# A change to a kernel

A Trainium2 kernel in Tile for eight cores. Each change is traced through the code before it is run; then its result is given, and at the end why.

## The inputs

From the reference program:

~~~python
D_MODEL = 1024
BATCH = 1
SEQ = 1024
DEPTH = 1
ATTN_W = D_MODEL // 2
N_ATTN_HEADS = 8
HEAD_DIM = ATTN_W // N_ATTN_HEADS
POOL_W = D_MODEL - ATTN_W
POOL_WINDOWS = (2, 4, 8, 16)
POOL_C = POOL_W // len(POOL_WINDOWS)
IN_COLS = 3 * ATTN_W + N_ATTN_HEADS + POOL_W
D_FF = 2816
CONV_W = 3
Q_BLOCK = 128
EPS = 1e-6
kernel_name = "hybrid_fox_pool_convffn_adaln"
_drawn_inputs = setup_float32
def setup_float32(seed: int = 0) -> dict:
    key = jax.random.key(0)
    ks = jax.random.split(key, 18)
    f32 = jnp.float32
    nrm = lambda k, shape, s: jax.random.normal(k, shape, f32) * s
    return {
        "x": nrm(ks[0], (BATCH, SEQ, D_MODEL), 1.0),
        "c": nrm(ks[1], (BATCH, D_MODEL), 1.0),
        "mod_w": nrm(ks[2], (DEPTH, D_MODEL, 6 * D_MODEL), 0.5 * D_MODEL ** -0.5),
        "mod_b": nrm(ks[3], (DEPTH, 6 * D_MODEL), 0.02),
        "norm1_g": 1.0 + nrm(ks[4], (DEPTH, D_MODEL), 0.02),
        "norm2_g": 1.0 + nrm(ks[5], (DEPTH, D_MODEL), 0.02),
        "w_in": nrm(ks[6], (DEPTH, D_MODEL, IN_COLS), D_MODEL ** -0.5),
        "b_f": jax.random.uniform(ks[7], (DEPTH, N_ATTN_HEADS), f32, 1.0, 6.0),
        "pool_w": nrm(ks[8], (DEPTH, len(POOL_WINDOWS), POOL_C, POOL_C), POOL_C ** -0.5),
        "pool_scale": 1.0 + nrm(ks[9], (DEPTH, POOL_W), 0.1),
        "w_out": nrm(ks[10], (DEPTH, ATTN_W + POOL_W, D_MODEL), (ATTN_W + POOL_W) ** -0.5),
        "ffn_up": nrm(ks[11], (DEPTH, D_MODEL, 2 * D_FF), D_MODEL ** -0.5),
        "ffn_conv_w": nrm(ks[12], (DEPTH, CONV_W, 2 * D_FF), CONV_W ** -0.5),
        "ffn_conv_b": nrm(ks[13], (DEPTH, 2 * D_FF), 0.02),
        "ffn_down": nrm(ks[14], (DEPTH, D_FF, D_MODEL), D_FF ** -0.5),
        "final_g": 1.0 + nrm(ks[15], (D_MODEL,), 0.02),
    }
def setup_float32(seed=0):
    import zlib
    import numpy as np
    out = dict(_drawn_inputs(seed))
    spreads = {}
    factors = {'norm1_g': 8.0, 'norm2_g': 8.0, 'pool_scale': 3.004, 'ffn_conv_b': 8.0, 'final_g': 2.855}
    for name, (base, spread) in spreads.items():
        noise = np.random.default_rng([zlib.crc32(name.encode()), seed]).standard_normal(out[name].shape)
        drawn = base * np.exp(spread * noise) if base else spread * noise
        out[name] = __import__('jax').numpy.asarray(drawn.astype(out[name].dtype))
    for name, factor in factors.items():
        out[name] = (out[name] * factor).astype(out[name].dtype)
    return out
def setup_inputs():
    return {k: jnp.asarray(v).astype(jnp.bfloat16) for k, v in setup_float32(0).items()}
~~~

## The kernel

This version passes the check below.

~~~python
import numpy as np
import ml_dtypes
from concourse import mybir
import concourse.bass as bass
from concourse.replica_groups import get_cc_xor_peer_info
BF = mybir.dt.bfloat16
F32 = mybir.dt.float32
A = mybir.AluOpType
AF = mybir.ActivationFunctionType
AX = mybir.AxisListType
G8 = [list(range(8))]
ALL = ("core_a", "core_b", "hbm")
NEG = -1.0e30
EPS = 1e-6
FT = ((0, 128), (128, 128), (256, 96))
def input_shard_spec():
    return {
        "w_out": (None, None, "core_a"),
        "ffn_down": (None, None, "core_a"),
        "final_g": ("core_a",),
    }
def _tables():
    k = np.arange(128)
    eye = np.eye(128, dtype=np.float32)
    sb = np.zeros((128, 384), np.float32)
    sb[:, 0:128] = eye
    sb[:, 128:256] = np.where(k[None, :] > k[:, None], NEG, 0.0)
    sb[:, 256:384] = np.where(k[:, None] > k[None, :], NEG, 0.0)
    sf = np.zeros((128, 384), np.float32)
    sf[:, 0:128] = eye
    sf[:, 128:256] = (k[:, None] <= k[None, :])
    sf[:, 256:384] = 1.0
    pb = np.zeros((8, 128, 272), np.float32)
    pf = np.zeros((8, 128, 10), np.float32)
    for r in range(8):
        w = (2, 4, 8, 16)[r // 2]
        d = k[None, :] - k[:, None]
        inside = (d >= 0) & (d < w)
        pb[r, :, 0:128] = inside / float(w) - eye
        pb[r, :, 128:256] = inside / np.minimum(k + 1, w)[None, :] - eye
        d2 = (k[None, :16] + 128) - k[:, None]
        pb[r, :, 256:272] = (d2 < w) / float(w)
        pf[r, :, 0] = 1.0 - r // 4
        pf[r, :, 1] = r // 4
        pf[r, :, 2 + r % 4] = 1.0
        pf[r, :, 6 + r % 4] = 1.0
    return sb.astype(ml_dtypes.bfloat16), sf, pb.astype(ml_dtypes.bfloat16), pf
def kernel(tc, ins, outs):
    nc = tc.nc
    ET = mybir.EngineType
    with tc.manual_schedule(engines={ET.PE, ET.Activation, ET.DVE, ET.SP, ET.Pool}):
        _body(tc, ins, outs)
def _body(tc, ins, outs):
    nc = tc.nc
    out = outs[0][0]
    n_sb, n_sf, n_pb, n_pf = _tables()
    t_sb = nc.inline_tensor(n_sb)
    t_sf = nc.inline_tensor(n_sf)
    t_pb = nc.inline_tensor(n_pb)
    t_pf = nc.inline_tensor(n_pf)
    SYNC = mybir.DependencyInfo(mybir.DependencyClass.Sync, mybir.DependencyReason.DATA)
    def after(later, earlier):
        tc.add_manual_dep(later.ins, earlier.ins.name, SYNC, reason="load order")
    x = ins["x"][0]
    mod_w = ins["mod_w"][0].rearrange("(k p) f -> p k f", p=128)
    w_in = ins["w_in"][0].rearrange("(k p) f -> p k f", p=128)
    w_out = ins["w_out"][0]
    up = ins["ffn_up"][0].rearrange("(k p) f -> p k f", p=128)
    dma = nc.sync.dma_start
    V, S, P, TE = nc.vector, nc.scalar, nc.gpsimd, nc.tensor
    from contextlib import ExitStack
    with ExitStack() as st:
        sb = st.enter_context(tc.sbuf_pool(name="sb", bufs=1))
        wk = st.enter_context(tc.sbuf_pool(name="wk", bufs=2))
        ps = st.enter_context(tc.psum_pool(name="ps", bufs=1))
        def mm_bank(shape=(128, 512), dtype=F32):
            return ps.tile(list(shape), dtype, name="mm", tag="mm", bufs=8)
        def T(name, shape, dtype=BF, tag=None):
            return sb.tile(list(shape), dtype, name=name, tag=tag or name)
        xn = T("xn", [128, 8, 1024], tag="b16a")
        xv = x.rearrange("(t p) f -> p t f", p=128)
        vec = T("vec", [29, 128])
        mbv = T("mbv", [2, 128])
        cst = T("cst", [128, 384])
        S.dma_start(out=vec[0:8, :], in_=ins["c"][:, :].rearrange("a (k p) -> (a k) p", p=128))
        S.dma_start(out=xn[:, 0, :], in_=xv[:, 0, :])
        S.dma_start(out=vec[8:16, :], in_=ins["norm1_g"][0:1, :].rearrange("a (k p) -> (a k) p", p=128))
        S.preload_act_table_set("natural_log_exp_and_others")
        dma(out=cst[:], in_=t_sb[:, :])
        pid = nc.sync.partition_id()
        mw1 = T("mw1", [128, 8, 256], tag="s4")
        for a in range(2):
            dma(out=mw1[:, 4 * a:4 * a + 4, :], in_=mod_w[:, 4 * a:4 * a + 4, bass.ds(pid * 256, 256)])
        mb = ins["mod_b"][0:1, :]
        dma(out=mbv[:], in_=mb[:, bass.ds(pid * 256, 256)].rearrange("a (k p) -> (a k) p", p=128))
        wvf = T("wvf", [128, 8, 65])
        wvs = T("wvs", [128, 8, 65])
        wus = T("wus", [128, 8, 64])
        wqk = T("wqk", [128, 8, 128])
        bf_b = T("bf_b", [128, 1])
        pwt = T("pwt", [128, 64])
        wug = T("wug", [128, 8, 128], tag="s2a")
        cfs = T("cfs", [128, 384], F32)
        dma(out=xn[:, 1, :], in_=xv[:, 1, :])
        dma(out=wvf[:, :, 0:64], in_=w_in[:, :, bass.ds(pid * 64 + 1024, 64)])
        dma(out=wvf[:, :, 64:65], in_=w_in[:, :, bass.ds(pid + 1536, 1)])
        dma(out=xn[:, 2, :], in_=xv[:, 2, :])
        gate0 = dma(out=xn[:, 3, :], in_=xv[:, 3, :])
        dma(out=bf_b[:], in_=ins["b_f"][0:1, bass.ds(pid, 1)].to_broadcast([128, 1]))
        dma(out=wqk[:, :, 0:64], in_=w_in[:, :, bass.ds(pid * 64, 64)])
        dma(out=wqk[:, :, 64:128], in_=w_in[:, :, bass.ds(pid * 64 + 512, 64)])
        dma(out=cfs[:], in_=t_sf[:, :])
        for t in range(4, 6):
            dma(out=xn[:, t, :], in_=xv[:, t, :])
        dma(out=wug[:], in_=w_in[:, :, bass.ds((pid // 2) * 128 + 1544, 128)])
        dma(out=pwt[:], in_=ins["pool_w"][0][bass.ds(pid // 2, 1), :, bass.ds((pid % 2) * 64, 64)].rearrange("a c d -> (a c) d"))
        for t in range(6, 8):
            dma(out=xn[:, t, :], in_=xv[:, t, :])
        dma(out=vec[24:28, :], in_=mb[:, bass.ds(pid * 512 + 2048, 512)].rearrange("a (k p) -> (a k) p", p=128))
        dma(out=vec[16:24, :], in_=ins["norm2_g"][0:1, :].rearrange("a (k p) -> (a k) p", p=128))
        for a in range(2):
            dma(out=vec[28:29, 64 * a:64 * a + 64], in_=ins["pool_scale"][0:1, bass.ds(pid * 64, 64)])
        cpb = T("cpb", [128, 272])
        dma(out=cpb[:], in_=t_pb[bass.ds(pid, 1), :, :].rearrange("a p f -> (a p) f"))
        cpf = T("cpf", [128, 10], F32)
        dma(out=cpf[:], in_=t_pf[bass.ds(pid, 1), :, :].rearrange("a p f -> (a p) f"))
        mw2 = T("mw2", [128, 8, 512], tag="b8")
        for a in range(2):
            dma(out=mw2[:, 4 * a:4 * a + 4, :], in_=mod_w[:, 4 * a:4 * a + 4, bass.ds(pid * 512 + 2048, 512)])
        wc = T("wc", [128, 8, 512])
        for a in range(2):
            dma(out=wc[64 * a:64 * a + 64, :, :], in_=w_out[512 * a:512 * a + 512, :].rearrange("(r p) f -> p r f", p=64))
        xo = T("xo", [128, 2, 512])
        rbp = pid % 4
        chp = pid // 4
        for h in range(2):
            dma(out=xo[:, h, :], in_=x[bass.ds(rbp * 128 + h * 512, 128), bass.ds(chp * 512, 512)])
        cwn = T("cwn", [8, 352])
        for gv in range(2):
            dma(out=cwn[3 * gv:3 * gv + 3, :], in_=ins["ffn_conv_w"][0][:, bass.ds(pid * 352 + gv * 2816, 352)])
            dma(out=cwn[6 + gv:7 + gv, :], in_=ins["ffn_conv_b"][0:1, bass.ds(pid * 352 + gv * 2816, 352)])
        wup = T("wup", [128, 8, 704])
        for a in range(4):
            for gv in range(2):
                dma(out=wup[:, 2 * a:2 * a + 2, gv * 352:(gv + 1) * 352],
                    in_=up[:, 2 * a:2 * a + 2, bass.ds(pid * 352 + gv * 2816, 352)])
        fgb = T("fgb", [128, 512])
        gate1 = dma(out=fgb[:], in_=ins["final_g"][:].unsqueeze(0).to_broadcast([128, 512]))
        wd = T("wd", [128, 3, 8, 512])
        dv = ins["ffn_down"][0].rearrange("(r c) f -> c r f", c=352)
        for i, (o, m) in enumerate(FT):
            for a in range(4):
                dma(out=wd[0:m, i, 2 * a:2 * a + 2, :], in_=dv[o:o + m, 2 * a:2 * a + 2, :])
        ident, maskS, maskT = cst[:, 0:128], cst[:, 128:256], cst[:, 256:384]
        identf, tri, onesf = cfs[:, 0:128], cfs[:, 128:256], cfs[:, 256:384]
        bandm, band0, bandh = cpb[:, 0:128], cpb[:, 128:256], cpb[:, 256:272]
        sel0, sel1, pmask = cpf[:, 0:1], cpf[:, 1:2], cpf[:, 2:10]
        mixg = [T(f"mixg{h}", [128, 8, 128]) for h in range(2)]
        m2g = T("m2g", [128, 8, 4], F32)
        x1g = [[T(f"x1g{h}{e}", [128, 8, 256]) for e in range(2)] for h in range(2)]
        sqg = [T(f"sqg{h}", [128, 8], F32) for h in range(2)]
        fg = [[T(f"fg{h}{i}", [128, 8, 128]) for i in range(3)] for h in range(2)]
        m1g = T("m1g", [128, 8, 2], F32)
        ygt = T("yg", [128, 2, 8, 258], F32, tag="yg")
        yg = [ygt[:, h] for h in range(2)]
        dsts = [ygt, m1g, m2g, *mixg, *x1g[0], *x1g[1], *sqg, *fg[0], *fg[1]]
        block = tc.collective(replica_groups=G8, shared_outs=[d[:] for d in dsts], sems=16)
        zz = T("zz", [128, 512])
        V.memset(zz[:], 0.0)
        cc = block.__enter__()
        s_m1, s_m2, s_mix0, s_mix1, s_x0, s_x1, s_q0, s_q1, s_y0, s_y1, *s_f = cc.sems
        late = {}
        ones_b = T("ones_b", [128, 1])
        V.memset(ones_b[:], 1.0)
        nhalf = T("nhalf", [128, 4], F32)
        P.memset(nhalf[:], -0.5)
        qa = T("qa", [128, 1024])
        ka = T("ka", [128, 1024])
        va = T("va", [128, 8, 130])
        ONE2 = 1.0 + 16256.0 / 8388608.0
        def fills():
            for t in (qa, ka):
                P.memset(t[64:128, :].bitcast(F32), 0.0)
            P.memset(qa[64:67, :].bitcast(F32), ONE2)
            P.memset(ka[96:98, :].bitcast(F32), ONE2)
            P.memset(va[:, :, 64:65], 1.0)
            P.memset(yg[0], 0.0)
        def gather(dst, src, sem, pattern="R p f -> S p R f"):
            inc = cc.remote_dma_broadcast_einops(dst, src, remote_sem=sem, repeat=pattern)
            cc.wait_inc(sem, inc, acquire=[dst])
        def a2a(dst, src, sem):
            inc = cc.remote_dma_broadcast_einops(dst, src, remote_sem=sem, rearrange="R p S f -> S p R f")
            cc.wait_inc(sem, inc, acquire=[dst])
        def mean_eps(dst, ssq):
            V.tensor_scalar(out=dst, in0=ssq, scalar1=1.0 / 1024.0, scalar2=EPS, op0=A.mult, op1=A.add)
        def warm(n):
            for _ in range(n):
                wp = mm_bank()
                TE.matmul(wp[:], zz[:, 0:128], zz[:], start=True, stop=True)
        warm(3)
        ctp = mm_bank([128, 8], BF)
        TE.transpose(ctp[:], vec[0:8, :], ident[0:8, 0:8])
        cs = T("cs", [128, 8], F32)
        V.tensor_copy(out=cs[:], in_=ctp[:])
        ce = T("ce", [128, 8], F32)
        S.activation(out=ce[:], in_=cs[:], func=AF.Exp, scale=-1.0)
        V.tensor_scalar(out=ce[:], in0=ce[:], scalar1=1.0, scalar2=None, op0=A.add)
        V.reciprocal(out=ce[:], in_=ce[:])
        V.tensor_tensor(out=cs[:], in0=cs[:], in1=ce[:], op=A.mult)
        cact = T("cact", [128, 8, 2])
        V.tensor_copy(out=cact[:, :, 0], in_=cs[:])
        V.tensor_tensor(out=cact[:, :, 1], in0=cs[:], in1=cact[:, :, 0], op=A.subtract)
        def matvec(name, w, n, bias):
            p = mm_bank([128, n, 2])
            for i in range(n):
                for k in range(8):
                    TE.matmul(p[:, i, :], w[:, k, i * 128:(i + 1) * 128], cact[:, k, :], start=(k == 0), stop=(k == 7))
            m = T(name, [128, n], F32)
            V.tensor_tensor(out=m[:], in0=p[:, :, 0], in1=bias, op=A.add)
            return m, V.tensor_tensor(out=m[:], in0=m[:], in1=p[:, :, 1], op=A.add)
        vecT = T("vecT", [128, 29], F32)
        xT = T("xT", [128, 8, 1024], tag="b16b")
        ssx = T("ssx", [128, 8], F32)
        rsx = T("rsx", [128, 8], F32)
        rhl = T("rhl", [128, 8, 2])
        rsb = T("rsb", [128, 1024], F32)
        def x_tmm(t):
            tp = mm_bank([128, 1024], BF)
            for k in range(8):
                TE.transpose(tp[:, k * 128:(k + 1) * 128], xn[:, t, k * 128:(k + 1) * 128], ident)
            return tp
        def x_tev(t, tp):
            dst = xT[:, :, t * 128:(t + 1) * 128]
            src = tp[:].rearrange("p (k f) -> p k f", k=8)
            if t % 2:
                V.tensor_copy(out=dst, in_=src)
            else:
                S.copy(out=dst, in_=src)
        def x_transpose(t):
            x_tev(t, x_tmm(t))
        def x_gram(t):
            x_gram_b(t, x_gram_a(t))
        def x_gram_a(t):
            gp = mm_bank([128, 128])
            for k in range(8):
                v = xT[:, k, t * 128:(t + 1) * 128]
                TE.matmul(gp[:], v, v, start=(k == 0), stop=(k == 7))
            return gp
        def x_gram_b(t, gp):
            junk = wk.tile([128, 128], BF, name="junk")
            V.scalar_tensor_tensor(out=junk[:], in0=gp[:], scalar=1.0, in1=ident, op0=A.mult, op1=A.mult, accum_out=ssx[:, t:t + 1])
        def x_rstd(h):
            b = slice(4 * h, 4 * h + 4)
            mean_eps(rsx[:, b], ssx[:, b])
            S.activation(out=rsx[:, b], in_=rsx[:, b], func=AF.Ln)
            S.activation(out=rsx[:, b], in_=rsx[:, b], func=AF.Exp, scale=-0.5)
        def x_rstd_b(h):
            b = slice(4 * h, 4 * h + 4)
            V.tensor_copy(out=rhl[:, b, 0], in_=rsx[:, b])
            V.tensor_tensor(out=rhl[:, b, 1], in0=rsx[:, b], in1=rhl[:, b, 0], op=A.subtract)
        def x_rbc(h):
            rp = mm_bank()
            for j in range(4):
                for c in range(2):
                    TE.matmul(rp[:, j * 128:(j + 1) * 128], rhl[:, 4 * h + j, c:c + 1].to_broadcast([128, 128]), ident, start=(c == 0), stop=(c == 1))
            S.copy(out=rsb[:, h * 512:(h + 1) * 512], in_=rp[:])
        wuT = T("wuT", [128, 8, 128], tag="s2b")
        def pool_weights():
            tp = mm_bank([128, 1024], BF)
            for k in range(8):
                TE.transpose(tp[:, k * 128:(k + 1) * 128], wug[:, k, :], ident)
            S.copy(out=wuT[:].rearrange("p k f -> p (k f)"), in_=tp[:])
        bu1 = T("bu1", [128, 2])
        bu = T("bu", [128, 64], F32)
        def pool_weights_b():
            bp = mm_bank([128, 1])
            for k in range(8):
                TE.matmul(bp[:], wuT_w(k), sh1[:, k:k + 1], start=(k == 0), stop=(k == 7))
            V.tensor_copy(out=bu1[:, 0:1], in_=bp[:])
            V.tensor_tensor(out=bu1[:, 1:2], in0=bp[:], in1=bu1[:, 0:1], op=A.subtract)
            up_ = mm_bank([128, 8, 64])
            for k in range(8):
                TE.matmul(up_[:, k, :], wuT[:, k, :], pwt[:], start=True, stop=True)
            V.tensor_tensor(out=wus[:], in0=up_[:], in1=a1[:].unsqueeze(2).to_broadcast([128, 8, 64]), op=A.mult)
            bq = mm_bank([128, 64])
            for c in range(2):
                TE.matmul(bq[:], bu1[:, c:c + 1].to_broadcast([128, 128]), pwt[:], start=(c == 0), stop=(c == 1))
            V.tensor_copy(out=bu[:], in_=bq[:])
        def wuT_w(k):
            return wug[:, k, :]
        a1 = T("a1", [128, 8], F32)
        sh1 = T("sh1", [128, 8])
        bqk = T("bqk", [128, 1], F32)
        bq8 = T("bq8", [64, 1], F32)
        bvf = T("bvf", [128, 65], F32)
        def scale_qk():
            bqp = mm_bank([128, 1])
            for k in range(8):
                TE.matmul(bqp[:], wqk[:, k, :], sh1[:, k:k + 1], start=(k == 0), stop=(k == 7))
            V.tensor_copy(out=bqk[:], in_=bqp[:])
            V.tensor_scalar(out=bq8[:], in0=bqk[0:64, :], scalar1=0.125, scalar2=None, op0=A.mult)
            for k in range(8):
                if k % 2:
                    S.mul(out=wqk[:, k, :], in_=wqk[:, k, :], mul=a1[:, k:k + 1])
                else:
                    V.tensor_scalar(out=wqk[:, k, :], in0=wqk[:, k, :], scalar1=a1[:, k:k + 1], scalar2=None, op0=A.mult)
        def scale_vf():
            V.tensor_tensor(out=wvs[:], in0=wvf[:], in1=a1[:].unsqueeze(2).to_broadcast([128, 8, 65]), op=A.mult)
            bvp = mm_bank([128, 65])
            for k in range(8):
                TE.matmul(bvp[:], sh1[:, k:k + 1].to_broadcast([128, 128]), wvf[:, k, :], start=(k == 0), stop=(k == 7))
            V.tensor_copy(out=bvf[:], in_=bvp[:])
            V.tensor_tensor(out=bvf[:, 64:65], in0=bvf[:, 64:65], in1=bf_b[:], op=A.add)
        zf = T("zf", [128, 8], F32)
        lf = T("lf", [128, 9], F32)
        pre = T("pre", [128, 8], F32)
        P.memset(lf[:, 0:1], 0.0)
        fs = T("fs", [128, 8, 3])
        def qk_mm(h):
            tok = slice(h * 512, (h + 1) * 512)
            qp = mm_bank()
            for k in range(8):
                TE.matmul(qp[:], wqk[:, k, :], xT[:, k, tok], start=(k == 0), stop=(k == 7))
            return qp
        def qk_evac(h, qp):
            tok = slice(h * 512, (h + 1) * 512)
            qt = wk.tile([128, 512], F32, name="qt", bufs=1)
            V.tensor_tensor(out=qt[:], in0=qp[:], in1=rsb[:, tok], op=A.mult)
            S.activation(out=qa[0:64, tok], in_=qt[0:64, :], func=AF.Identity, bias=bq8[:], scale=0.125)
            V.tensor_scalar(out=ka[0:64, tok], in0=qt[64:128, :], scalar1=bqk[64:128, :], scalar2=None, op0=A.add)
        def project(t, p, w):
            for k in range(8):
                TE.matmul(p[:, t % 4, :], xT[:, k, t * 128:(t + 1) * 128], w[:, k, :], start=(k == 0), stop=(k == 7))
        def scaled(h, p, name, n):
            z = wk.tile([128, 4, n], F32, name=name, tag="act", bufs=3)
            V.tensor_tensor(out=z[:], in0=p[:, :, 0:n], in1=rsx[:, 4 * h:4 * h + 4].unsqueeze(2).to_broadcast([128, 4, n]), op=A.mult)
            return z
        def vf_evac(h, p):
            b = slice(4 * h, 4 * h + 4)
            z = scaled(h, p, "zv", 65)
            V.tensor_tensor(out=zf[:, b], in0=z[:, :, 64], in1=bvf[:, 64:65].to_broadcast([128, 4]), op=A.add)
            P.tensor_tensor(out=va[:, b, 0:64], in0=z[:, :, 0:64], in1=bvf[:, 0:64].unsqueeze(1).to_broadcast([128, 4, 64]), op=A.add)
        def u_mm(h):
            p = mm_bank([128, 4, 64])
            for t in range(4 * h, 4 * h + 4):
                project(t, p, wus)
            return p
        def u_evac(h, p):
            b = slice(4 * h, 4 * h + 4)
            z = scaled(h, p, "zu", 64)
            P.tensor_tensor(out=va[:, b, 65:129], in0=z[:], in1=bu[:].unsqueeze(1).to_broadcast([128, 4, 64]), op=A.add)
        def forget_a(h):
            b = slice(4 * h, 4 * h + 4)
            mn = wk.tile([128, 4], F32, name="mn")
            na = wk.tile([128, 4], F32, name="na")
            S.activation(out=na[:], in_=zf[:, b], func=AF.Abs)
            V.tensor_scalar(out=mn[:], in0=zf[:, b], scalar1=0.0, scalar2=None, op0=A.min)
            S.activation(out=na[:], in_=na[:], func=AF.Exp, scale=-1.0)
            S.activation(out=na[:], in_=na[:], func=AF.Ln, bias=1.0)
            V.tensor_tensor(out=lf[:, 4 * h + 1:4 * h + 5], in0=mn[:], in1=na[:], op=A.subtract)
            n = 4 * h + 4
            V.tensor_tensor_scan(out=pre[:, 0:n], data0=onesf[:, 0:n], data1=lf[:, 0:n], initial=0.0, op0=A.mult, op1=A.add)
        def forget_b(h):
            b = slice(4 * h, 4 * h + 4)
            fp = mm_bank([128, 4])
            TE.matmul(fp[:], tri, lf[:, 4 * h + 1:4 * h + 5], start=True, stop=False)
            TE.matmul(fp[:], onesf, pre[:, b], start=False, stop=True)
            nf = wk.tile([128, 4], F32, name="nf")
            V.tensor_scalar(out=fs[:, b, 0], in0=fp[:], scalar1=-1.0, scalar2=None, op0=A.mult)
            V.scalar_tensor_tensor(out=nf[:], in0=fp[:], scalar=-1.0, in1=fs[:, b, 0], op0=A.mult, op1=A.subtract)
            V.tensor_copy(out=fs[:, b, 1], in_=nf[:])
            V.tensor_tensor(out=fs[:, b, 2], in0=nf[:], in1=fs[:, b, 1], op=A.subtract)
        def forget_c(h):
            tp = mm_bank()
            for j in range(4):
                TE.matmul(tp[64:67, j * 128:(j + 1) * 128], fs[:, 4 * h + j, :], ident, start=True, stop=True)
            S.copy(out=ka[64:67, h * 512:(h + 1) * 512], in_=tp[64:67, :])
        mix = [T(f"mix{h}", [128, 2, 512]) for h in range(2)]
        mneg = T("mneg", [128, 2, 8], F32)
        mhl = T("mhl", [128, 8, 2])
        pTs = [None, None]
        def pool_part(h):
            pp = mm_bank()
            for j in range(4):
                t = 4 * h + j
                TE.matmul(pp[64:128, j * 128:(j + 1) * 128], va[:, t, 65:129], band0 if t == 0 else bandm, start=True, stop=(t == 0))
                if t > 0:
                    TE.matmul(pp[64:128, j * 128:j * 128 + 16], va[:, t - 1, 65:129], bandh, start=False, stop=True)
            S.activation(out=mix[h][64:128, 0, :], in_=pp[64:128, :], func=AF.Identity, bias=0.0, scale=vecT[64:128, 28:29])
            P.tensor_copy(out=mix[h][64:128, 1, :], in_=mix[h][64:128, 0, :])
        def s_rows(i):
            n = (i + 1) * 128
            for c, c0 in enumerate(range(0, n, 512)):
                c1 = min(n, c0 + 512)
                sn = mm_bank()
                TE.matmul(sn[:, 0:c1 - c0], qa[0:67, i * 128:(i + 1) * 128], ka[0:67, c0:c1], start=True, stop=c1 != n)
                if c1 == n:
                    TE.matmul(sn[:, i * 128 - c0:n - c0], ident, maskS, start=False, stop=True)
                V.tensor_reduce(out=mneg[:, c, i:i + 1], in_=sn[:, 0:c1 - c0], axis=AX.X, op=A.max, negate=True)
        def s_max(h):
            hb = slice(4 * h, 4 * h + 4)
            if h:
                V.tensor_tensor(out=mneg[:, 0, hb], in0=mneg[:, 0, hb], in1=mneg[:, 1, hb], op=A.min)
            V.tensor_copy(out=mhl[:, hb, 0], in_=mneg[:, 0, hb])
            V.tensor_tensor(out=mhl[:, hb, 1], in0=mneg[:, 0, hb], in1=mhl[:, hb, 0], op=A.subtract)
        def s_max_t(h):
            tp = mm_bank()
            for j in range(4):
                TE.matmul(tp[96:98, j * 128:(j + 1) * 128], mhl[:, 4 * h + j, :], ident, start=True, stop=True)
            S.copy(out=qa[96:98, h * 512:(h + 1) * 512], in_=tp[96:98, :])
        def s_cols(h, j):
            if pTs[h] is None:
                pTs[h] = T(f"pT{h}", [128, 4 * h + 4, 512], tag=("pT0", "b8")[h])
            lo = max(j - 4 * h, 0) * 128
            sp = mm_bank()
            TE.matmul(sp[:, lo:512], ka[0:98, j * 128:(j + 1) * 128], qa[0:98, h * 512 + lo:(h + 1) * 512], start=True, stop=(j < 4 * h))
            if j >= 4 * h:
                TE.matmul(sp[:, lo:lo + 128], ident, maskT, start=False, stop=True)
            S.activation(out=pTs[h][:, j, lo:512], in_=sp[:, lo:512], func=AF.Exp)
        def attn_out(h):
            pv = mm_bank([128, 4, 65])
            for qi in range(4):
                for j in range(4 * h + qi + 1):
                    TE.matmul(pv[:, qi, :], pTs[h][:, j, qi * 128:(qi + 1) * 128], va[:, j, 0:65], start=(j == 0), stop=(j == 4 * h + qi))
            rc = wk.tile([128, 4, 1], F32, name="rc")
            V.reciprocal(out=rc[:], in_=pv[:, :, 64:65])
            at = wk.tile([128, 4, 64], BF, name="at")
            V.tensor_tensor(out=at[:], in0=pv[:, :, 0:64], in1=rc[:].to_broadcast([128, 4, 64]), op=A.mult)
            return at
        def attn_mix(h, at):
            tps = [mm_bank([64, 512], BF) for _ in range(2)]
            for tp2 in tps:
                for qi in range(4):
                    TE.transpose(tp2[:, qi * 128:(qi + 1) * 128], at[:, qi, :], ident)
            S.copy(out=mix[h][0:64, 1, :], in_=tps[0][:])
            V.tensor_copy(out=mix[h][0:64, 0, :], in_=tps[1][:])
            a2a(mixg[h][:], mix[h][:].rearrange("p c (r f) -> p (c r) f", r=4), (s_mix0, s_mix1)[h])
        m2v = m2g[:].rearrange("p r i -> p (r i)")
        g1 = T("g1", [128, 4], F32)
        g2 = T("g2", [128, 4], F32)
        g2hl = T("g2hl", [128, 4, 2])
        a2o = T("a2o", [128, 4], F32)
        a2 = T("a2", [128, 8], F32)
        sh2 = T("sh2", [128, 8])
        def pick(t, lo, hi):
            V.tensor_scalar(out=t[:], in0=lo, scalar1=sel0, scalar2=None, op0=A.mult)
            V.scalar_tensor_tensor(out=t[:], in0=hi, scalar=sel1, in1=t[:], op0=A.mult, op1=A.add)
        def mod2():
            pick(g1, m2v[:, 0:4], m2v[:, 4:8])
            V.scalar_tensor_tensor(out=a2[:], in0=m2v[:, 16:24], scalar=1.0, in1=vecT[:, 16:24], op0=A.add, op1=A.mult)
            pick(a2o, a2[:, 0:4], a2[:, 4:8])
            pick(g2, m2v[:, 24:28], m2v[:, 28:32])
            V.tensor_copy(out=sh2[:], in_=m2v[:, 8:16])
            V.tensor_copy(out=g2hl[:, :, 0], in_=g2[:])
            V.tensor_tensor(out=g2hl[:, :, 1], in0=g2[:], in1=g2hl[:, :, 0], op=A.subtract)
        def mod2_g2b():
            gp = mm_bank()
            g2b = late["g2b"] = T("g2b", [128, 512], F32, tag="s2a")
            for ct in range(4):
                for c in range(2):
                    TE.matmul(gp[:, ct * 128:(ct + 1) * 128], g2hl[:, ct, c:c + 1].to_broadcast([128, 128]), ident, start=(c == 0), stop=(c == 1))
            S.copy(out=g2b[:], in_=gp[:])
        def x_own():
            xoT = late["xoT"] = T("xoT", [128, 2, 4, 128], tag="s2b")
            for h in range(2):
                tp = mm_bank([128, 4, 128], BF)
                for ct in range(4):
                    TE.transpose(tp[:, ct, :], xo[:, h, ct * 128:(ct + 1) * 128], ident)
                S.copy(out=xoT[:, h, :, :], in_=tp[:])
        x1n = T("x1n", [128, 2, 512], F32, tag="s4")
        x1fs = [None, None]
        def mix_out(h):
            x1f = x1fs[h] = wk.tile([128, 4, 128], F32, name="x1f", bufs=2)
            x1b = wk.tile([128, 4, 128], BF, name="x1b", bufs=2)
            sq = wk.tile([128, 4, 128], BF, name="sq", bufs=2)
            for ct in range(4):
                op = mm_bank([128, 128])
                for r in range(8):
                    TE.matmul(op[:], wc[:, r, ct * 128:(ct + 1) * 128], mixg[h][:, r, :], start=(r == 0), stop=(r == 7))
                V.scalar_tensor_tensor(out=x1f[:, ct, :], in0=op[:], scalar=g1[:, ct:ct + 1], in1=late["xoT"][:, h, ct, :], op0=A.mult, op1=A.add)
                V.tensor_scalar(out=x1b[:, ct, :], in0=x1f[:, ct, :], scalar1=a2o[:, ct:ct + 1], scalar2=None, op0=A.mult)
                S.activation(out=sq[:, ct, :], in_=x1f[:, ct, :], func=AF.Square)
                if ct % 2:
                    e = ct // 2
                    sem = (s_x0, s_x1)[h]
                    inc = cc.remote_dma_broadcast_einops(x1g[h][e][:], x1b[:, 2 * e:2 * e + 2, :].rearrange("p c f -> p (c f)"), remote_sem=sem, repeat="R p f -> S p R f")
            cc.wait_inc(sem, 2 * inc, acquire=[t[:] for t in x1g[h]])
            sqs_[h] = sq
        sqs_ = [None, None]
        def mix_sq(h):
            sq = sqs_[h]
            sqp = mm_bank([128, 1])
            for ct in range(4):
                TE.matmul(sqp[:], sq[:, ct, :], ones_b[:], start=(ct == 0), stop=(ct == 3))
            sqs = wk.tile([128, 1], F32, name="sqs")
            V.tensor_copy(out=sqs[:], in_=sqp[:])
            gather(sqg[h][:].unsqueeze(2), sqs[:], (s_q0, s_q1)[h])
        def x1_nat(h):
            tp = mm_bank()
            for ct in range(4):
                TE.transpose(tp[:, ct * 128:(ct + 1) * 128], x1fs[h][:, ct, :], identf)
            S.copy(out=x1n[:, h, :], in_=tp[:])
        def ktile(h, k):
            return x1g[h][k % 4 // 2][:].rearrange("p (c r) (t f) -> p c t r f", c=2, t=2)[:, k // 4, k % 2]
        rbs = [None, None]
        def norm2_a(h):
            s4 = wk.tile([128, 4], F32, name="s4")
            V.tensor_tensor(out=s4[:], in0=sqg[h][:, 0:4], in1=sqg[h][:, 4:8], op=A.add)
            mean_eps(s4[:], s4[:])
            rb16 = rbs[h] = wk.tile([128, 4], BF, name="rb16")
            if h == 0:
                S.activation(out=s4[:], in_=s4[:], func=AF.Ln)
                S.activation(out=rb16[:], in_=s4[:], func=AF.Exp, scale=-0.5)
            else:
                P.tensor_tensor(out=s4[:], in0=s4[:], in1=nhalf[:], op=A.pow)
                V.tensor_copy(out=rb16[:], in_=s4[:])
        def norm2_b(h):
            rb16 = rbs[h]
            rp = mm_bank()
            for b in range(4):
                TE.matmul(rp[:, b * 128:(b + 1) * 128], rb16[:, b:b + 1].to_broadcast([128, 128]), ident, start=True, stop=True)
            rs = wk.tile([128, 512], BF, name="rs")
            S.copy(out=rs[:], in_=rp[:])
            for k in range(8):
                src = ktile(h, k)
                V.tensor_tensor(out=src, in0=src, in1=rs[:].rearrange("p (r f) -> p r f", r=4), op=A.mult)
        cwf = T("cwf", [128, 3, 8], F32)
        nb = T("nb", [128, 3, 2], F32)
        cbb = T("cbb", [128, 3, 2], F32)
        def ffn_consts():
            cp = mm_bank([128, 3, 8], BF)
            bp = mm_bank([128, 3, 2])
            for i, (o, m) in enumerate(FT):
                TE.transpose(cp[0:m, i, :], cwn[:, o:o + m], ident[0:8, 0:8])
            for i, (o, m) in enumerate(FT):
                for gv in range(2):
                    for k in range(8):
                        TE.matmul(bp[0:m, i, gv:gv + 1], wup[:, k, gv * 352 + o:gv * 352 + o + m], sh2[:, k:k + 1], start=(k == 0), stop=(k == 7))
            return cp, bp
        def ffn_consts_b(cp, bp):
            at_ = late["a"] = T("a", [128, 3, 2, 1026], tag="b16b")
            for sl, m in ((slice(0, 2), 128), (slice(2, 3), 96)):
                n = sl.stop - sl.start
                V.tensor_copy(out=cwf[0:m, sl, :], in_=cp[0:m, sl, :])
                V.tensor_scalar(out=nb[0:m, sl, :], in0=bp[0:m, sl, :], scalar1=-1.0, scalar2=None, op0=A.mult)
                V.tensor_reduce(out=cbb[0:m, sl, :], in_=cwf[0:m, sl, 0:6].rearrange("p i (g j) -> p i g j", g=2), axis=AX.X, op=A.add)
                V.tensor_tensor(out=cbb[0:m, sl, :], in0=cbb[0:m, sl, :], in1=bp[0:m, sl, :], op=A.mult)
                V.tensor_tensor(out=cbb[0:m, sl, :], in0=cbb[0:m, sl, :], in1=cwf[0:m, sl, 6:8], op=A.add)
                V.tensor_copy(out=at_[0:m, sl, :, 0:2], in_=nb[0:m, sl, :].unsqueeze(3).to_broadcast([m, n, 2, 2]))
        cvs = {}
        def up_mm(h, i, gv):
            o, m = FT[i]
            p = mm_bank()
            for k in range(8):
                TE.matmul(p[0:m, :], wup[:, k, gv * 352 + o:gv * 352 + o + m], ktile(h, k), start=(k == 0), stop=(k == 7))
            return p
        def up_conv(h, i, gv, p):
            o, m = FT[i]
            a = late["a"][:, i, gv, :]
            s = 2 + h * 512
            S.copy(out=a[0:m, s:s + 512], in_=p[0:m, :])
            t0 = wk.tile([128, 512], BF, name="t0")
            S.activation(out=t0[0:m, :], in_=p[0:m, :], func=AF.Identity, bias=cbb[0:m, i, gv:gv + 1], scale=cwf[0:m, i, 3 * gv + 2:3 * gv + 3])
            t1 = wk.tile([128, 512], BF, name="t1")
            V.scalar_tensor_tensor(out=t1[0:m, :], in0=a[0:m, s - 1:s + 511], scalar=cwf[0:m, i, 3 * gv + 1:3 * gv + 2], in1=t0[0:m, :], op0=A.mult, op1=A.add)
            t2 = wk.tile([128, 512], BF, name=f"t2{gv}")
            V.scalar_tensor_tensor(out=t2[0:m, :], in0=a[0:m, s - 2:s + 510], scalar=cwf[0:m, i, 3 * gv:3 * gv + 1], in1=t1[0:m, :], op0=A.mult, op1=A.add)
            cvs[gv] = t2
        def up_act(h, i):
            o, m = FT[i]
            th = wk.tile([128, 512], BF, name="th")
            S.activation(out=th[0:m, :], in_=cvs[0][0:m, :], func=AF.Silu)
            at = wk.tile([128, 2, 512], BF, name="act", tag="act", bufs=3)
            V.tensor_tensor(out=at[0:m, 0, :], in0=th[0:m, :], in1=cvs[1][0:m, :], op=A.mult)
            P.tensor_copy(out=at[0:m, 1, :], in_=at[0:m, 0, :])
            a2a(fg[h][i][0:m], at[0:m].rearrange("p c (r f) -> p (c r) f", r=4), s_f[3 * h + i])
        def ffn_up(h, i):
            for gv in range(2):
                up_conv(h, i, gv, up_mm(h, i, gv))
            up_act(h, i)
        def ffn_down(h):
            x2 = wk.tile([128, 512], F32, name="x2", bufs=1)
            yo = wk.tile([128, 258], F32, name="yo", bufs=2)
            for e in range(2):
                c = slice(256 * e, 256 * e + 256)
                p = mm_bank([128, 256])
                n = 0
                for i, (o, m) in enumerate(FT):
                    for r in range(8):
                        TE.matmul(p[:], fg[h][i][0:m, r, :], wd[0:m, i, r, c], start=(n == 0), stop=(n == 23))
                        n += 1
                V.tensor_tensor(out=x2[:, c], in0=p[:], in1=late["g2b"][:, c], op=A.mult)
                V.tensor_tensor(out=x2[:, c], in0=x2[:, c], in1=x1n[:, h, c], op=A.add)
                junk = wk.tile([128, 256], BF, name="junk2")
                S.activation(out=junk[:], in_=x2[:, c], func=AF.Square, accum_out=yo[:, 256 + e:257 + e])
                V.tensor_tensor(out=yo[:, 128 * e:128 * e + 128].bitcast(BF), in0=x2[:, c], in1=fgb[:, c], op=A.mult)
            to_root(h, yo)
        def to_root(h, yo):
            arrivals = {}
            for arm in tc.SwitchCoreId([mybir.EngineType.Pool], n=512):
                rank = arm.logical % 8
                root = arm.logical - rank
                if root not in arrivals:
                    arrivals[root] = sum(get_cc_xor_peer_info(root + r, r, node_id_4=arm.node_id_4).peer_dma_mask.bit_count() for r in range(8))
                to = get_cc_xor_peer_info(arm.logical, rank, node_id_4=arm.node_id_4)
                cc.remote_dma(yg[h][:, rank, :], yo[:], remote_sem=(s_y0, s_y1)[h], pid=to.peer_pid, routing_id=to.peer_routing_id, dma_engine_mask=to.peer_dma_mask)
                if rank == 0:
                    cc.wait_inc((s_y0, s_y1)[h], arrivals[root], acquire=[yg[h]])
        def final(h):
            rs = wk.tile([128, 4], F32, name="rsf")
            r2 = wk.tile([128, 4, 2], F32, name="rsf2")
            V.tensor_tensor(out=r2[:], in0=yg[h][:, 0:4, 256:258], in1=yg[h][:, 4:8, 256:258], op=A.add)
            V.tensor_tensor(out=rs[:], in0=r2[:, :, 0], in1=r2[:, :, 1], op=A.add)
            mean_eps(rs[:], rs[:])
            S.activation(out=rs[:], in_=rs[:], func=AF.Ln)
            S.activation(out=rs[:], in_=rs[:], func=AF.Exp, scale=-0.5)
            for r in (0, 4, 1, 5, 2, 6, 3, 7):
                y = yg[h][:, r, 0:256].bitcast(BF)
                o = late["o"][:, h, r, :]
                if h == 0 and r in (4, 6, 7):
                    P.tensor_scalar(out=o, in0=y, scalar1=rs[:, r % 4:r % 4 + 1], scalar2=None, op0=A.mult)
                elif r in (0, 2, 3) if h == 0 else r in (4, 6, 7):
                    S.mul(out=o, in_=y, mul=rs[:, r % 4:r % 4 + 1])
                else:
                    V.tensor_scalar(out=o, in0=y, scalar1=rs[:, r % 4:r % 4 + 1], scalar2=None, op0=A.mult)
                t = h * 512 + (r % 4) * 128
                dma(out=out[t:t + 128, (r // 4) * 512:(r // 4) * 512 + 512], in_=o)
        btp = mm_bank([128, 2], BF)
        TE.transpose(btp[:], mbv[:], ident[0:2, 0:2])
        mbT = T("mbT", [128, 2], F32)
        after(gate0, V.tensor_copy(out=mbT[:], in_=btp[:]))
        m1, m1w = matvec("m1", mw1, 2, mbT[:])
        gather(m1g[:], m1[:], s_m1)
        fills()
        x_transpose(0)
        V.memset(yg[1], 0.0)
        vtp = mm_bank([128, 16], BF)
        TE.transpose(vtp[:], vec[0:16, :], ident[0:16, 0:16])
        V.tensor_copy(out=vecT[:, 0:16], in_=vtp[:])
        x_transpose(1)
        x_gram(0)
        x_transpose(2)
        x_gram(1)
        m1v = m1g[:].rearrange("p r i -> p (r i)")
        V.scalar_tensor_tensor(out=a1[:], in0=m1v[:, 8:16], scalar=1.0, in1=vecT[:, 8:16], op0=A.add, op1=A.mult)
        V.tensor_copy(out=sh1[:], in_=m1v[:, 0:8])
        scale_vf()
        x_gram(2)
        x_transpose(3)
        vp0 = mm_bank([128, 4, 65])
        project(0, vp0, wvs)
        project(1, vp0, wvs)
        project(2, vp0, wvs)
        x_gram(3)
        x_rstd(0)
        project(3, vp0, wvs)
        x_rstd_b(0)
        vf_evac(0, vp0)
        scale_qk()
        x_rbc(0)
        tp4 = x_tmm(4)
        forget_a(0)
        forget_b(0)
        qp = qk_mm(0)
        forget_c(0)
        qk_evac(0, qp)
        x_tev(4, tp4)
        pool_weights()
        tp5 = x_tmm(5)
        x_tev(5, tp5)
        for i in range(4):
            s_rows(i)
        pool_weights_b()
        tp6 = x_tmm(6)
        s_max(0)
        up0 = u_mm(0)
        x_tev(6, tp6)
        s_max_t(0)
        tp7 = x_tmm(7)
        u_evac(0, up0)
        x_tev(7, tp7)
        gp4 = x_gram_a(4)
        gp5 = x_gram_a(5)
        for j in range(4):
            s_cols(0, j)
        x_gram_b(4, gp4)
        x_gram_b(5, gp5)
        vtp = mm_bank([128, 29], BF)
        TE.transpose(vtp[:], vec[:, :], ident[0:29, 0:29])
        V.tensor_copy(out=vecT[:, 16:29], in_=vtp[:, 16:29])
        pool_part(0)
        x_gram(6)
        x_gram(7)
        x_rstd(1)
        at0 = attn_out(0)
        vp1 = mm_bank([128, 4, 65])
        for t in range(4, 8):
            project(t, vp1, wvs)
        attn_mix(0, at0)
        m2, m2w = matvec("m2", mw2, 4, vecT[:, 24:28])
        gather(m2g[:], m2[:], s_m2)
        x_rstd_b(1)
        vf_evac(1, vp1)
        x_rbc(1)
        forget_a(1)
        qp = qk_mm(1)
        forget_b(1)
        forget_c(1)
        qk_evac(1, qp)
        x_own()
        up1 = u_mm(1)
        u_evac(1, up1)
        mod2()
        mix_out(0)
        for i in range(4, 8):
            s_rows(i)
        cp, bp = ffn_consts()
        s_max(1)
        mix_sq(0)
        s_max_t(1)
        pool_part(1)
        ffn_consts_b(cp, bp)
        mod2_g2b()
        s_cols(1, 0)
        s_cols(1, 1)
        s_cols(1, 2)
        s_cols(1, 3)
        s_cols(1, 4)
        s_cols(1, 5)
        s_cols(1, 6)
        s_cols(1, 7)
        norm2_a(0)
        norm2_b(0)
        at1 = attn_out(1)
        p0 = up_mm(0, 0, 0)
        S.preload_act_table_set("silu_and_others")
        attn_mix(1, at1)
        up_conv(0, 0, 0, p0)
        x1_nat(0)
        p1 = up_mm(0, 0, 1)
        up_conv(0, 0, 1, p1)
        up_act(0, 0)
        mix_out(1)
        p0 = up_mm(0, 1, 0)
        mix_sq(1)
        wd_gate = cc.last_trigger
        up_conv(0, 1, 0, p0)
        p1 = up_mm(0, 1, 1)
        up_conv(0, 1, 1, p1)
        up_act(0, 1)
        p0 = up_mm(0, 2, 0)
        norm2_a(1)
        after(gate1, wd_gate)
        x1_nat(1)
        up_conv(0, 2, 0, p0)
        p1 = up_mm(0, 2, 1)
        norm2_b(1)
        up_conv(0, 2, 1, p1)
        up_act(0, 2)
        ffn_up(1, 0)
        ffn_up(1, 1)
        ffn_up(1, 2)
        S.preload_act_table_set("natural_log_exp_and_others")
        late["o"] = T("o", [128, 2, 8, 512], tag="b16a")
        ffn_down(0)
        final(0)
        ffn_down(1)
        final(1)
        block.__exit__(None, None, None)
~~~

## The check

Each version is built for the chip and then run in the instruction-level simulator with its race detector on. The run must end, and the outputs must be finite and agree with the reference within bounds. A version can fail by a data race, a semaphore race, a deadlock, NaN or inf, wrong values, a read of memory that it has not written, or a refusal by the build. The simulator fills memory that was never written with NaN and refuses most reads of bytes that still belong to an earlier tile. Tile gives a tile its slot at its first write; tiles of one tag take their slots in the order in which the code first writes them, while other ready work may be reordered; a deadlock over slots is found when the kernel is built.

## Change 1, to the kernel above

~~~diff
--- before.py
+++ after.py
@@ -110,9 +110,9 @@
         dma(out=wqk[:, :, 0:64], in_=w_in[:, :, bass.ds(pid * 64, 64)])
         dma(out=wqk[:, :, 64:128], in_=w_in[:, :, bass.ds(pid * 64 + 512, 64)])
         dma(out=cfs[:], in_=t_sf[:, :])
+        dma(out=wug[:], in_=w_in[:, :, bass.ds((pid // 2) * 128 + 1544, 128)])
         for t in range(4, 6):
             dma(out=xn[:, t, :], in_=xv[:, t, :])
-        dma(out=wug[:], in_=w_in[:, :, bass.ds((pid // 2) * 128 + 1544, 128)])
         dma(out=pwt[:], in_=ins["pool_w"][0][bass.ds(pid // 2, 1), :, bass.ds((pid % 2) * 64, 64)].rearrange("a c d -> (a c) d"))
         for t in range(6, 8):
             dma(out=xn[:, t, :], in_=xv[:, t, :])
@@ -185,6 +185,7 @@
             P.memset(ka[96:98, :].bitcast(F32), ONE2)
             P.memset(va[:, :, 64:65], 1.0)
             P.memset(yg[0], 0.0)
+            P.memset(yg[1], 0.0)
         def gather(dst, src, sem, pattern="R p f -> S p R f"):
             inc = cc.remote_dma_broadcast_einops(dst, src, remote_sem=sem, repeat=pattern)
             cc.wait_inc(sem, inc, acquire=[dst])
@@ -216,7 +217,9 @@
                 for k in range(8):
                     TE.matmul(p[:, i, :], w[:, k, i * 128:(i + 1) * 128], cact[:, k, :], start=(k == 0), stop=(k == 7))
             m = T(name, [128, n], F32)
-            V.tensor_tensor(out=m[:], in0=p[:, :, 0], in1=bias, op=A.add)
+            first = V.tensor_tensor(out=m[:], in0=p[:, :, 0], in1=bias, op=A.add)
+            if name == "m1":
+                after(gate0, first)
             return m, V.tensor_tensor(out=m[:], in0=m[:], in1=p[:, :, 1], op=A.add)
         vecT = T("vecT", [128, 29], F32)
         xT = T("xT", [128, 8, 1024], tag="b16b")
@@ -247,7 +250,7 @@
                 TE.matmul(gp[:], v, v, start=(k == 0), stop=(k == 7))
             return gp
         def x_gram_b(t, gp):
-            junk = wk.tile([128, 128], BF, name="junk")
+            junk = wk.tile([128, 128], BF, name="junk", bufs=2)
             V.scalar_tensor_tensor(out=junk[:], in0=gp[:], scalar=1.0, in1=ident, op0=A.mult, op1=A.mult, accum_out=ssx[:, t:t + 1])
         def x_rstd(h):
             b = slice(4 * h, 4 * h + 4)
@@ -282,6 +285,7 @@
             for k in range(8):
                 TE.matmul(up_[:, k, :], wuT[:, k, :], pwt[:], start=True, stop=True)
             V.tensor_tensor(out=wus[:], in0=up_[:], in1=a1[:].unsqueeze(2).to_broadcast([128, 8, 64]), op=A.mult)
+        def pool_bias():
             bq = mm_bank([128, 64])
             for c in range(2):
                 TE.matmul(bq[:], bu1[:, c:c + 1].to_broadcast([128, 128]), pwt[:], start=(c == 0), stop=(c == 1))
@@ -300,10 +304,10 @@
             V.tensor_copy(out=bqk[:], in_=bqp[:])
             V.tensor_scalar(out=bq8[:], in0=bqk[0:64, :], scalar1=0.125, scalar2=None, op0=A.mult)
             for k in range(8):
-                if k % 2:
+                if k in (1, 4):
                     S.mul(out=wqk[:, k, :], in_=wqk[:, k, :], mul=a1[:, k:k + 1])
                 else:
-                    V.tensor_scalar(out=wqk[:, k, :], in0=wqk[:, k, :], scalar1=a1[:, k:k + 1], scalar2=None, op0=A.mult)
+                    (P if k % 2 else V).tensor_scalar(out=wqk[:, k, :], in0=wqk[:, k, :], scalar1=a1[:, k:k + 1], scalar2=None, op0=A.mult)
         def scale_vf():
             V.tensor_tensor(out=wvs[:], in0=wvf[:], in1=a1[:].unsqueeze(2).to_broadcast([128, 8, 65]), op=A.mult)
             bvp = mm_bank([128, 65])
@@ -628,107 +632,107 @@
         btp = mm_bank([128, 2], BF)
         TE.transpose(btp[:], mbv[:], ident[0:2, 0:2])
         mbT = T("mbT", [128, 2], F32)
-        after(gate0, V.tensor_copy(out=mbT[:], in_=btp[:]))
+        V.tensor_copy(out=mbT[:], in_=btp[:])
+        warm(2)
         m1, m1w = matvec("m1", mw1, 2, mbT[:])
         gather(m1g[:], m1[:], s_m1)
         fills()
         x_transpose(0)
-        V.memset(yg[1], 0.0)
         vtp = mm_bank([128, 16], BF)
         TE.transpose(vtp[:], vec[0:16, :], ident[0:16, 0:16])
         V.tensor_copy(out=vecT[:, 0:16], in_=vtp[:])
+        warm(2)
         x_transpose(1)
         x_gram(0)
+        warm(2)
         x_transpose(2)
-        x_gram(1)
+        gp1 = x_gram_a(1)
         m1v = m1g[:].rearrange("p r i -> p (r i)")
         V.scalar_tensor_tensor(out=a1[:], in0=m1v[:, 8:16], scalar=1.0, in1=vecT[:, 8:16], op0=A.add, op1=A.mult)
         V.tensor_copy(out=sh1[:], in_=m1v[:, 0:8])
         scale_vf()
+        x_gram_b(1, gp1)
+        tp3 = x_tmm(3)
         x_gram(2)
-        x_transpose(3)
         vp0 = mm_bank([128, 4, 65])
         project(0, vp0, wvs)
+        x_tev(3, tp3)
         project(1, vp0, wvs)
         project(2, vp0, wvs)
+        scale_qk()
         x_gram(3)
         x_rstd(0)
         project(3, vp0, wvs)
+        pool_weights()
         x_rstd_b(0)
         vf_evac(0, vp0)
-        scale_qk()
         x_rbc(0)
         tp4 = x_tmm(4)
         forget_a(0)
+        warm(1)
         forget_b(0)
+        x_tev(4, tp4)
         qp = qk_mm(0)
         forget_c(0)
         qk_evac(0, qp)
-        x_tev(4, tp4)
-        pool_weights()
+        pool_weights_b()
         tp5 = x_tmm(5)
-        x_tev(5, tp5)
+        tp6 = x_tmm(6)
         for i in range(4):
             s_rows(i)
-        pool_weights_b()
-        tp6 = x_tmm(6)
+            if i == 0:
+                x_tev(6, tp6)
         s_max(0)
         up0 = u_mm(0)
-        x_tev(6, tp6)
         s_max_t(0)
+        x_tev(5, tp5)
+        gp4 = x_gram_a(4)
+        u_evac(0, up0)
+        pool_bias()
         tp7 = x_tmm(7)
-        u_evac(0, up0)
-        x_tev(7, tp7)
-        gp4 = x_gram_a(4)
-        gp5 = x_gram_a(5)
         for j in range(4):
             s_cols(0, j)
         x_gram_b(4, gp4)
-        x_gram_b(5, gp5)
-        vtp = mm_bank([128, 29], BF)
-        TE.transpose(vtp[:], vec[:, :], ident[0:29, 0:29])
+        x_tev(7, tp7)
+        x_gram(5)
+        TE.transpose((vtp := mm_bank([128, 29], BF))[:], vec[:, :], ident[0:29, 0:29])
         V.tensor_copy(out=vecT[:, 16:29], in_=vtp[:, 16:29])
         pool_part(0)
         x_gram(6)
-        x_gram(7)
+        at0 = attn_out(0)
+        gp7 = x_gram_a(7)
+        attn_mix(0, at0)
+        x_gram_b(7, gp7)
         x_rstd(1)
-        at0 = attn_out(0)
         vp1 = mm_bank([128, 4, 65])
         for t in range(4, 8):
             project(t, vp1, wvs)
-        attn_mix(0, at0)
+        x_rstd_b(1)
+        vf_evac(1, vp1)
         m2, m2w = matvec("m2", mw2, 4, vecT[:, 24:28])
         gather(m2g[:], m2[:], s_m2)
-        x_rstd_b(1)
-        vf_evac(1, vp1)
         x_rbc(1)
         forget_a(1)
+        x_own()
+        forget_b(1)
         qp = qk_mm(1)
-        forget_b(1)
         forget_c(1)
         qk_evac(1, qp)
-        x_own()
-        up1 = u_mm(1)
-        u_evac(1, up1)
         mod2()
         mix_out(0)
+        up1 = u_mm(1)
         for i in range(4, 8):
             s_rows(i)
+        u_evac(1, up1)
+        mix_sq(0)
         cp, bp = ffn_consts()
         s_max(1)
-        mix_sq(0)
         s_max_t(1)
         pool_part(1)
         ffn_consts_b(cp, bp)
         mod2_g2b()
-        s_cols(1, 0)
-        s_cols(1, 1)
-        s_cols(1, 2)
-        s_cols(1, 3)
-        s_cols(1, 4)
-        s_cols(1, 5)
-        s_cols(1, 6)
-        s_cols(1, 7)
+        for j in range(8):
+            s_cols(1, j)
         norm2_a(0)
         norm2_b(0)
         at1 = attn_out(1)
~~~

### Trace

1. Hunks in order:
 - The `wug` load moves ahead of the `xn` loads for tiles 4 and 5 (sync queue; tag "s2a").
 - `fills()` gains `P.memset(yg[1], 0.0)`; the `V.memset` of the same half goes.
 - In `matvec`, the first add is named and, for "m1", `gate0` is made to depend on it; the dependency on the `mbT` copy goes.
 - `junk` gets an explicit `bufs=2`.
 - `pool_weights_b` is cut in two: the `bq` matmuls and the copy into `bu` become `pool_bias()`.
 - `scale_qk`: k=1,4 on Scalar; k=0,2,6 on Vector; k=3,5,7 on Pool.
 - The main sequence is reordered with `warm` calls added; it touches the "mm" banks (8 slots), `xT`, `wus`, `bu`, `va`, `vecT`, tag "act" and tag "s2b".

2. `wug` load. It writes all of `wug`; readers are `pool_weights` and `wuT_w`, both later. The next "s2a" user is `g2b`, in `mod2_g2b`, after `pool_weights_b` has read `wug`. Closed.

3. `yg[1]`. Pool now zeroes `ygt[:, 1]`, an SBUF F32 operand, in place of Vector. The first remote arrival for it comes through `to_root(1)`, at the end of the kernel. Pool may write SBUF. Closed.

4. `gate0` edge. Does a load that the m1 add needs sit behind `gate0`? The add needs `btp` (from `mbv`), `mw1`, `cact` (from `vec[0:8]`) and `ident` (`cst`). `mbv`, `mw1` and `cst` are issued on sync before `gate0`, and `vec[0:8]` on the scalar queue. The edge points from an earlier load to a later one; no cycle. `bias` is `mbT`, written by `V.tensor_copy(out=mbT[:], in_=btp[:])` just before. Closed.

5. `junk`: the pool `wk` already has `bufs=2`, so nothing changes.

6. `scale_qk`. The eight `bqp` matmuls read unscaled `wqk` first, and Tile tracks the write-after-read. The Pool operands are SBUF bf16 with an SBUF [128,1] scalar from `a1`. Nothing is in PSUM, which the Trainium skill's PSUM page forbids to Pool. Each k goes to exactly one engine: 3 Vector, 2 Scalar, 3 Pool, 8 in all. `a1` and `sh1` are written before `scale_vf`, hence before this. Closed.

7. Early half of the sequence. `vp0` lives across `bqp`, `gp` of `x_gram(3)` and the `pool_weights` bank: 4 banks at most. `x_tev(3, tp3)` writes `xT` tile 3 before `x_gram(3)` and `project(3)`. `x_rstd(0)` follows grams 0 to 3. `tp4` is held over `warm(1)` and `fp`: 3 banks. `qk_mm(0)` reads tiles 0 to 3 and follows `scale_qk`. Closed.

8. Split of the pool weights. Lines that remain in `pool_weights_b`: `bu1` columns 0 and 1 from `bp`, then `up_`, then `V.tensor_tensor(out=wus[:], ...)`. So `wus` is ready for `u_mm(0)`. Lines that move: the `bq` matmuls and `V.tensor_copy(out=bu[:], in_=bq[:])`. Question: who reads `bu`, and is that after `pool_bias()`? The only reader is `u_evac`: `P.tensor_tensor(out=va[:, b, 65:129], in0=z[:], in1=bu[:].unsqueeze(1).to_broadcast([128, 4, 64]), op=A.add)`.

9. The order of the new calls is:
 - `up0 = u_mm(0)`
 - `s_max_t(0)`
 - `x_tev(5, tp5)`
 - `gp4 = x_gram_a(4)`
 - `u_evac(0, up0)`
 - `pool_bias()`
 - `tp7 = x_tmm(7)`

 `u_evac(0, up0)` with h=0 takes `b = slice(0, 4)`, makes `z` from `up0`, then has Pool read all of `bu` [128, 64] F32. The first and only write of `bu` is traced in `pool_bias()`, one call later.

10. Could another write stand before it? `bu = T("bu", [128, 64], F32)` only names the tile with tag "bu"; no memset and no DMA has it as output, and no other tile carries that tag. Dependencies follow traced accesses, so the read has no producer to wait for; the later copy can only be ordered after the read, as a write after a read. A slot comes only with the first write, so at the read the tile has no slot of its own and no data. In the passing order `pool_weights_b()` held the copy and ran before `u_evac(0, up0)`. No schedule repairs this. The fault stands.

11. Consequence if the read were let through: `va[:, 0:4, 65:129]` would carry the NaN fill into `pool_part(0)` and `mix[0]`. The read itself comes first.

12. Banks, middle part. From `tp5`: `tp6`, four `sn`, `up0`, the `s_max_t` bank make 8 allocations including `tp5`; `x_tev(5)` frees it before `gp4`. From `gp4`: `bq`, `tp7`, four `sp` make 7, then `x_gram_b(4)`. Closed.

13. Banks, late part. `up1 = u_mm(1)` is followed by `s_rows(4..7)`; n = 640, 768, 896, 1024, each two chunks, so 8 `sn` banks while `up1` is held, 9 allocations for 8 slots. The eighth `sn` can take the slot of the first, whose reduce has already been traced, since slots come from a free pool. A strict ring would need `up1` released by a Vector read queued behind the eighth reduce. Slots are taken from a free pool, so no stop is shown here.

14. Rest. `x_own()` precedes `mix_out(0)`, and `wuT` on "s2b" was last read in `pool_weights_b`. `x_rstd(1)` follows grams 4 to 7. `vecT[:, 16:29]` is written before `pool_part(0)`, `m2` and `mod2`. `u_evac(1, up1)` reads `bu` long after `pool_bias()` and writes `va` before `pool_part(1)`. Tag "act" keeps the order zv, zu, zv, zu, act. Closed.

15. Weighing. The read of `bu` in `u_evac(0, up0)` before its only write is certain on every schedule and is met in the first half of the kernel; the bank question of step 13 is only a possibility. NaN in the pooled branch would be the after-effect. The forecast is a failure by reading memory never written.

Verdict before the run: it reads memory that it has not written, or goes out of bounds (chance of passing: 3 in 100).

### Result

The version read memory that it had not written, or went out of bounds.

~~~text
concourse.bass_interp.WorkerFailure: Worker process crashed during simulation: 1 (exit code 1), 2 (exit code 1), 3 (exit code 1), 4 (exit code 1), 5 (exit code 1), 6 (exit code 1), 7 (exit code 1), 8 (exit code 1)
Worker 1 raised RuntimeError: Attempt to read data for sbuf tensor bu_248 (id: 62) accessed memory that's uninitialized
(The other workers' errors are in this exception's `raised`, and on stderr.)
~~~

## Trying a fix

Step 10 found this fault. The message's `bu_248` is the tile `bu`, reported uninitialized by worker 1, and all eight workers crashed. The repair must put its write in `pool_bias()` before the read in `u_evac(0, up0)`; swapping the two calls keeps the split.

~~~diff
--- before.py
+++ after.py
@@ -688,6 +688,6 @@
         x_tev(5, tp5)
         gp4 = x_gram_a(4)
+        pool_bias()
         u_evac(0, up0)
-        pool_bias()
         tp7 = x_tmm(7)
         for j in range(4):
~~~

The copy into `bu` now precedes both `u_evac` calls, and its inputs `bu1` and `pwt` are ready. The `bq` bank is taken while `up0` and `gp4` are held, well under 8 slots. The remaining risk is the stretch where `up1` is held over eight `sn` banks in `s_rows(4)` to `s_rows(7)`. A free pool can reuse the first reduced bank, so a pass is expected. Chance of passing: 87 in 100.

The patched version passed the check.

The run confirms that with `pool_bias()` ahead of `u_evac(0, up0)` the whole version passes; it was not run on a chip. The patch cures the fault and keeps the split. It gives up only the multiply that makes `z` being queued on Vector ahead of the copy into `bu`. The other reader, `u_evac(1, up1)`, already came later and needs no mending. No run tested any other hunk alone.

## Why change 1 failed

The rule is Tile's: a semaphore is derived from traced accesses, so a read traced ahead of the only write of a tile does not wait for that write. In the passing kernel the copy sat inside `pool_weights_b()`, which ran before `u_evac(0, up0)`.

On a chip (not run) Pool would add whatever bytes SBUF held to the not yet pooled values of the first four token tiles. `pool_part(0)` reads them, and so does `pool_part(1)` through `va[:, t - 1, 65:129]` at t = 4, so the results would be wrong.

The trace in hindsight. The forecast was right, for the right cause; steps 8 to 10 decided it. Step 4 is false in "from an earlier load to a later one": `after(gate0, first)` runs from a Vector add to the `gate0` load; its no-cycle finding stands. The other counts recompute: 3, 3 and 2 of 8 in step 6, 8 and 7 allocations in step 12, 9 in step 13. Step 10's "has no slot of its own" rests on the stated slot rule; the message shows only that the bytes were uninitialized. Step 13 leaned on the free-pool allocation of slots; it named no fault, and the patched version keeps that order and passed.

To carry over. When a helper is split and its second half is called later, list the tiles, or parts of tiles, that this half writes and check that every call that needs those values comes after it.
